# A change to a kernel

A Trainium2 kernel in raw Bass. Each change is traced through the code before it is run; then its result is given, and at the end why.

## The inputs

From the reference program:

~~~python
D_MODEL = 1024
BATCH = 1
SEQ = 512
DEPTH = 2
DEC_BATCH = 8
DEC_SEQ = 1
PAST_LEN = 2048
PAGE_SIZE = 128
PLE_DIM = 256
N_MIXERS = 2
N_A = (DEPTH + 1) // 2
N_B = DEPTH // 2
EPS = 1e-6
ML_HEADS = 4
ML_DV = D_MODEL // ML_HEADS
ML_DK = ML_DV // 2
ML_CHUNK = 64
ML_HK = ML_HEADS * ML_DK
ML_IN = 2 * ML_HK + 2 * D_MODEL + 2 * ML_HEADS
FORGET_BIAS = 3.0
SW_HEADS = 16
SW_KV_HEADS = 4
SW_HD = D_MODEL // SW_HEADS
SW_GROUP = SW_HEADS // SW_KV_HEADS
WINDOW = 128
SW_BLOCK = WINDOW
SW_IN = (SW_HEADS + 2 * SW_KV_HEADS) * SW_HD
ROPE_THETA = 10000.0
D_FF = 2816
CONV_W = 3
kernel_name = "hybrid_mlstm_swa_convffn_decode_step"
_drawn_inputs = setup_inputs
def setup_inputs(seed: int = 0) -> dict:
    key = jax.random.key(seed)
    ks = iter(jax.random.split(key, 32))
    def nrm(shape, scale=1.0):
        return jax.random.normal(next(ks), shape, jnp.float32) * scale
    nbuf = min(WINDOW, PAST_LEN)
    D = D_MODEL
    return {
        "x_prompt": nrm((BATCH, SEQ, D)),
        "x_sample": nrm((DEC_BATCH, DEC_SEQ, D)),
        "p_prompt": nrm((DEPTH, BATCH, SEQ, PLE_DIM)),
        "p_sample": nrm((DEPTH, DEC_BATCH, DEC_SEQ, PLE_DIM)),
        "state_mlstm_C": nrm((N_A, DEC_BATCH, ML_HEADS, ML_DK, ML_DV)),
        "state_mlstm_n": nrm((N_A, DEC_BATCH, ML_HEADS, ML_DK)),
        "state_mlstm_m": nrm((N_A, DEC_BATCH, ML_HEADS)),
        "cache_swa_k": nrm((N_B, DEC_BATCH, nbuf, SW_KV_HEADS, SW_HD)),
        "cache_swa_v": nrm((N_B, DEC_BATCH, nbuf, SW_KV_HEADS, SW_HD)),
        "state_conv": nrm((DEPTH, DEC_BATCH, CONV_W - 1, 2 * D_FF)),
        "g_pre_mix": 1.0 + nrm((DEPTH, D), 0.02),
        "g_post_mix": 1.0 + nrm((DEPTH, D), 0.02),
        "g_pre_ffn": 1.0 + nrm((DEPTH, D), 0.02),
        "g_post_ffn": 1.0 + nrm((DEPTH, D), 0.02),
        "g_ple": 1.0 + nrm((DEPTH, D), 0.02),
        "ml_w_in": nrm((N_A, D, ML_IN), D ** -0.5),
        "ml_b_gate": nrm((N_A, 2 * ML_HEADS), 0.1) + jnp.repeat(jnp.array([0.0, FORGET_BIAS], jnp.float32), ML_HEADS),
        "ml_w_out": nrm((N_A, D, D), D ** -0.5),
        "sw_w_in": nrm((N_B, D, SW_IN), D ** -0.5),
        "sw_sinks": nrm((N_B, SW_HEADS), 0.5),
        "sw_w_out": nrm((N_B, SW_HEADS * SW_HD, D), (SW_HEADS * SW_HD) ** -0.5),
        "ffn_w_up": nrm((DEPTH, D, 2 * D_FF), D ** -0.5),
        "ffn_conv_w": nrm((DEPTH, CONV_W, 2 * D_FF), CONV_W ** -0.5),
        "ffn_conv_b": nrm((DEPTH, 2 * D_FF), 0.02),
        "ffn_w_down": nrm((DEPTH, D_FF, D), D_FF ** -0.5),
        "ple_w_proj": nrm((DEPTH, PLE_DIM, D), PLE_DIM ** -0.5),
        "ple_w_gate": nrm((DEPTH, D, D), D ** -0.5),
    }
def setup_inputs(seed=0):
    import zlib
    import numpy as np
    out = dict(_drawn_inputs(seed))
    spreads = {}
    factors = {'g_post_ffn': 3.377, 'g_ple': 200.0, 'sw_sinks': 8.0}
    for name, (base, spread) in spreads.items():
        noise = np.random.default_rng([zlib.crc32(name.encode()), seed]).standard_normal(out[name].shape)
        drawn = base * np.exp(spread * noise) if base else spread * noise
        out[name] = __import__('jax').numpy.asarray(drawn.astype(out[name].dtype))
    for name, factor in factors.items():
        out[name] = (out[name] * factor).astype(out[name].dtype)
    return out
~~~

## The kernel

This version passes the check below. Parts that the changes do not touch are left out, as marked.

~~~python
from contextlib import ExitStack
import concourse.bass as bass
from concourse import mybir
F32 = mybir.dt.float32
F32R = mybir.dt.float32r
ALU = mybir.AluOpType
ACT = mybir.ActivationFunctionType
AXX = mybir.AxisListType.X
P = 128
D = 1024
KT = D // P
SEQ, DEC = 512, 8
# ... lines 13 to 19 left out
HD = 64
# ... lines 21 to 23 left out
PAST, WINDOW, THETA = 2048, 128, 10000.0
# ... lines 25 to 33 left out
STAGES = [("kv", 13, KT), ("qo", 12, KT), ("mout", KT, KT),
# ... lines 35 to 38 left out
COUNT = {name: n for name, n, _ in STAGES}
# ... lines 40 to 43 left out
for _s in ORDER:
    CHUNK0[_s] = _c
    for _k in range(COUNT[_s]):
# ... lines 47 to 58 left out
for _s in ORDER:
# ... lines 60 to 64 left out
    elif _s[:2] != "pw":
        _r += COUNT[_s]
# ... lines 67 to 73 left out
XSET = {"kv": 0, "mout": KT, "up0": 2 * KT, "ple0": 4 * KT, "qkv": 6 * KT, "sout": 7 * KT, "up1": 8 * KT,
        "ple1": 10 * KT}
SQ0 = {"kv": 0, "up0": KT, "ple0": 3 * KT, "up1": 5 * KT, "ple1": 7 * KT}
ADD0 = {"mout": 0, "down0": 2 * KT, "sout": 4 * KT, "down1": 6 * KT}
ROOT = {("kv", 0): 1, ("mout", 0): 2, ("mout", 1): 3, ("down0", 0): 4, ("down0", 1): 5, ("qkv", 0): 6,
# ... lines 79 to 82 left out
C_IDENT, C_ONES, C_CAUSAL, C_PERM, C_BAND = 0, P, 2 * P, 3 * P, 4 * P
# ... lines 84 to 86 left out
C_ALL = C_EYE + DEC * DEC
# ... lines 88 to 90 left out
        self.eng, self.sem, self.n = eng, sem, 0
# ... lines 92 to 97 left out
def build(nc, g):
    with ExitStack() as ctx:
# ... lines 100 to 114 left out
        def sem(name):
            return ctx.enter_context(nc.semaphore(name))
# ... lines 117 to 124 left out
        wH, wL, raw = [], [], []
        def weight_slot(i, region):
            wH.append(region(f"wH{i}", [P, blocks[i] * P], F32R))
            where = region.top
            wL.append(region(f"wL{i}", [P, blocks[i] * P], F32R))
            raw.append(at(f"raw{i}", [P, blocks[i] * P], where))
# ... lines 131 to 142 left out
        const = sb("const", [P, C_ALL])
# ... lines 144 to 147 left out
        ident = const[:, C_IDENT:C_IDENT + P]
        ones = const[:, C_ONES:C_ONES + P]
        causal = const[:, C_CAUSAL:C_CAUSAL + P]
        perm = const[:, C_PERM:C_PERM + P]
        band = const[:, C_BAND:C_BAND + 2 * P]
        sel = const[0:NH, C_SEL:C_SEL + NH * P].rearrange("k (h m) -> k h m", h=NH)
        hot = const[:, C_HOT:C_HOT + NH * NH].rearrange("p (h m) -> p h m", h=NH)
        three = const[:, C_THREE:C_THREE + DEC]
        eye = const[:, C_EYE:C_EYE + DEC * DEC]
# ... lines 157 to 220 left out
        assert sw.top >= em.top and after_px + KT * T * 4 <= extra_at
        kc = sw("kc", [P, DEC, 2, WINDOW + 1])
        vc = sw("vc", [P, DEC, NKV * HD])
        cos_t = sw("cos_t", [P, T])
        sin_t = sw("sin_t", [P, T])
        qpad = sw("qpad", [P, DEC * 2, P])
        vnew = sw("vnew", [DEC, NKV * HD])
        sinks = sw("sinks", [P, NQ + 1])
        identR = sw("identR", [P, P], F32R)
        bandR = sw("bandR", [P, 2 * P], F32R)
        sm = sw("sm", [P, 2, 4, 4])
        sp = sw("sp", [P, WINDOW + 1])
        spd = sw("spd", [P, P])
        spT = sw("spT", [P, 2 * P])
        sst = sw("sst", [P, 8])
        tile = [psum(f"tile{k}", [P, 2, 512]) for k in range(2)]
        sums = psum("sums", [P, 2, 512])
        side = psum("side", [P, 2, 512])
# ... lines 239 to 244 stand in the diff
        s_acc, s_ss, s_root, s_rootp = sem("acc_done"), sem("sum_ready"), sem("root_ready"), sem("pre_root_ready")
        s_yr, s_dve, s_act = sem("y_read"), sem("dve_step"), sem("act_step")
        s_ma, s_pw, s_pwr = sem("first_half_done"), sem("p_product"), sem("p_product_read")
        s_cps = sem("c_prompt_stored")
        s_cw, s_pv0, s_ca, s_cc = sem("conv_in"), sem("conv_past"), sem("conv_first"), sem("conv_done")
        s_silu, s_gated, s_hh, s_hid = sem("silu_done"), sem("gated"), sem("hid_high"), sem("hid_ready")
        s_x_rest = sem("x_rest_in")
        s_zero, s_stok, s_st_t = sem("stacks_zero"), sem("num_rows"), sem("num_turned")
        s_c1, s_update, s_added = sem("conv_second"), sem("update_ready"), sem("update_added")
        s_pad, s_p, s_ph, s_pr = sem("pad_zero"), sem("p_in"), sem("p_high"), sem("p_ready")
        s_sig, s_side = sem("sigmoid_done"), sem("side_read")
        s_psq = sem("ple_square")
        s_out = sem("stored")
        s_st, s_nabs, s_ln, s_rows, s_rexp = (sem("state_in"), sem("gate_abs"), sem("gate_ln"),
                                              sem("rows_ready"), sem("rows_exp"))
        s_cols, s_dml, s_wcol, s_bcr = sem("cols_ready"), sem("col_shift"), sem("wcol_ready"), sem("cols_read")
        s_turn, s_trd, s_tra, s_tsr = sem("turned"), sem("turn_read_dve"), sem("turn_read_act"), sem("turn_samples")
        s_mb, s_diag, s_expd, s_score, s_prob = (sem("m_spread"), sem("diag_ready"), sem("decay_ready"),
# ... lines 263 to 281 left out
        def tokens(q):
            return slice(q * HT, (q + 1) * HT)
        def ahead(stage, k):
            while k >= COUNT[stage]:
                stage, k = ORDER[ORDER.index(stage) + 1], k - COUNT[stage]
            return stage, k
        def depth(c):
            return next(DEPTHK[s] for s in reversed(ORDER) if CHUNK0[s] <= c)
        def halves(ap):
            return ap.rearrange("p (q t) -> p q t", q=2)
        def bank(stage, c):
            if stage[:2] == "up":
                return side if c == 2 else tile[c % 2 if c < SPLIT else (c + 1) % 2]
            if stage[:4] == "down":
                return tile[(c + 1) % 2]
            if stage[:3] == "ple":
                return side if c == 2 else tile[(c + 1) % 2 if c < SPLIT else c % 2]
            return tile[(READ0[stage] + c) % 2 if stage in ("kv", "qo") else c % 2]
        def unit_bank(c, q):
            n = (KT * q + c) % 4
            return tile[n // 2][:, n % 2, 0:HT]
# ... lines 303 to 309 stand in the diff
                    sp.wait_ge(s_mm, BEFORE[c] + 1)
                if stage == "mout" and k == NRING:
                    sp.wait_ge(s_snum, DEC)
                if stage == "mout" and k == NRING + 1:
                    sp.wait_ge(s_num, NH)
                    for b in range(2):
                        sp.wait_ge(s_cst[b], 16 * DEC // 2)
                if stage == "mout" and k == NRING + 2:
                    sp.wait_ge(s_cps, 16)
                    sp.wait_ge(s_afin, NH + 1)
                if stage == "sout" and k == NRING:
                    sp.wait_ge(s_pv, 4 * NB)
                    sp.wait_ge(s_satt, 1)
# ... lines 323 to 333 stand in the diff
        def _(pool):
            nc.gpsimd.memset(eps[:], EPS).then_inc(s_eps, 1)
            nc.gpsimd.memset(kst[:].bitcast(F32), 0.0).then_inc(s_zero, 1)
            nc.gpsimd.memset(vst3[:].bitcast(F32), 0.0).then_inc(s_zero, 1)
# ... lines 338 to 343 stand in the diff
            pool.dma_start(prev[:], g.conv_prev[0]).then_inc(s_cw, 16)
            pool.dma_start(g.conv_old, g.conv_prev[:, :, :, 1, :]).then_inc(s_out, 16)
            pool.dma_start(g.v_s[0:WINDOW - 1], g.vc_in[1:WINDOW]).then_inc(s_out, 16)
            stored = 2
            for b in range(DEC):
                pool.wait_ge(s_cnew, b + 1)
                pool.dma_start(g.c_s[b], cring[:, b % 2]).then_inc(s_cst[b % 2], 16)
                if b + 2 < DEC:
                    pool.wait_ge(s_cst[b % 2], 16 * (b // 2 + 1))
                    pool.wait_ge(s_snum, b + 1)
                    pool.dma_start(cring[:, b % 2], g.c_in[b + 2]).then_inc(s_cin[b % 2], 16)
            pool.wait_ge(s_prod, 1)
            pool.dma_start(g.n_s, nst[:]).then_inc(s_out, 16)
            pool.wait_ge(s_rows, 1)
            pool.dma_start(g.m_all, mout[:]).then_inc(s_out, 16)
            pool.wait_ge(s_cfr, NH)
            pool.dma_start(g.c_p, cfin[:]).then_inc(s_cps, 16)
            stored += 2
            for b in range(2):
# ... lines 363 to 398 left out
        def turned_to(i):
            if i < NH:
                return ktok[:, :, i, :], ktoks[:, i, :]
            n, half = divmod(i - NH, 2)
            return vtok[:, :, n, half * P:half * P + P], vtoks[:, n, half * P:half * P + P]
# ... lines 404 to 406 left out
        def _(act):
            chain = Chain(act, s_act)
            def high(stage, k):
                c = CHUNK0[stage] + k
                j, n = SLOT[c], depth(c) * P
                act.wait_ge(s_raw[j], 16 * USED[c])
                nc.scalar.activation(wH[j][:, 0:n], raw[j][:, 0:n], ACT.Copy).then_inc(s_high, 1)
# ... lines 414 to 424 left out
            def inputs(stage, k, q, layer, norm):
                act.wait_ge(s_added, ADD0[POST[stage]] + KT * q + k + 1)
                nc.scalar.activation(xH[:, k, tokens(q)], h[:, k, tokens(q)], ACT.Copy,
                                     scale=gains[:, layer, norm, k:k + 1]).then_inc(s_xh, 1)
                if k >= 2:
                    act.wait_ge(s_squ, SQ0[stage] + KT * q + k - 1)
                nc.scalar.activation(sq[:, k % 2, tokens(q)], h[:, k, tokens(q)], ACT.Square).then_inc(s_sq, 1)
            def y_unit(stage, y, c, q):
                if stage[:4] == "down":
                    if q == 0:
                        act.wait_ge(s_ma, MA0[stage] + 1)
                    else:
                        act.wait_ge(s_mm, CHUNK0[stage] + COUNT[stage])
                    src, k, acc0 = bank(stage, c)[:, q, 0:HT], c, ACC0[stage] + 1
                else:
                    if q == 0:
                        act.wait_ge(s_ma, MA0[stage] + c + 1)
                    else:
                        act.wait_ge(s_mm, CHUNK0[stage] + c + 1)
                    src, k, acc0 = unit_bank(c, q), c, ACC0[stage] + 1 + (KT - 1) * q
                nc.scalar.activation(y[:, k, tokens(q)], src, ACT.Copy)
# ... lines 446 to 457 stand in the diff
                    act.wait_ge(s_squ, k - 1)
                nc.scalar.activation(sq[:, k % 2, :], h[:, k, :], ACT.Square).then_inc(s_sq, 1)
            high("kv", 1)
            act.wait_ge(s_squ, KT)
            act.wait_ge(s_eps, 1)
            nc.scalar.activation(halves(rstd[:]), sums[:, :, 0:HT], ACT.Sqrt, bias=eps[:, 0:1],
                                 scale=1.0 / D).then_inc(s_root, 1)
            for c in range(COUNT["kv"]):
                high(*ahead("kv", c + 2))
                if c == 0:
                    act.wait_ge(s_nabs, 1)
                    chain.link(nc.scalar.activation(u[0:NH, 1, 0:T], u[0:NH, 1, 0:T], ACT.Exp))
                    nc.scalar.activation(u[0:NH, 1, 0:T], u[0:NH, 1, 0:T], ACT.Ln, bias=1.0).then_inc(s_ln, 1)
            act.wait_ge(s_rows, 1)
            nc.scalar.activation(erow, brow[:], ACT.Exp, scale=-1.0).then_inc(s_rexp, 1)
            nc.scalar.activation(srow[:], srow[:], ACT.Exp).then_inc(s_rexp, 1)
            for i in range(1, 3 * NH, 2):
                act.wait_ge(s_turn, i + 1)
                nc.scalar.activation(turned_to(i)[0], side[:, 1, :].rearrange("p (b c) -> p b c", b=NB),
                                     ACT.Copy).then_inc(s_tra, 1)
            act.wait_ge(s_dml, 1)
            nc.scalar.activation(wcol[:], wcol[:], ACT.Exp).then_inc(s_wcol, 1)
            for c in range(COUNT["qo"]):
                high(*ahead("qo", c + 2))
# ... lines 482 to 485 left out
            high("mout", 2)
# ... lines 487 to 501 left out
            for k in range(KT):
                act.wait_ge(s_afin, k // 2 + 2)
                nc.scalar.activation(xH[:, k, :], o_tile(k), ACT.Copy).then_inc(s_xh, 1)
            def feed_forward(layer, mixer, y):
# ... lines 506 to 508 left out
                for c in range(KT):
                    if c + NRING < KT:
                        high(mixer, c + NRING)
# ... lines 512 to 520 left out
                high(up, 0)
# ... lines 522 to 524 left out
                high(up, 1)
# ... lines 526 to 528 left out
                high(up, 2)
# ... lines 530 to 536 left out
                for k in range(KT):
                    inputs(up, k, 1, layer, G_PRE_FFN)
                    if k in (2, 5):
                        high(up, 3 + k // 4)
                pre_root(up, 1)
                def hid_high(p):
                    act.wait_ge(s_gated, FT * layer + p + 1)
                    nc.scalar.activation(touch[:], eps[:], ACT.Copy)
                    nc.scalar.activation(hidH[:, p, :], cv[:], ACT.Copy).then_inc(s_hh, 1)
                for c in range(UP):
                    if c >= SPLIT:
                        high(*ahead(up, c + 2))
# ... lines 549 to 560 left out
                for c in range(COUNT[down] - 2):
                    high(down, c + 2)
                    if c == 4:
                        act.wait_ge(s_p, 16 * (layer + 1))
                        nc.scalar.activation(pH[:], pin[:], ACT.Copy).then_inc(s_ph, 1)
                    if c % 2:
# ... lines 567 to 569 left out
                        nc.scalar.activation(halves(y_down[:, k, :]), src, ACT.Copy)
# ... lines 571 to 573 left out
                high(pw, 0)
                load_sqrt()
                def p_copy(j):
                    for q in range(2):
# ... lines 578 to 581 left out
                        nc.scalar.activation(pwo[:, j, tokens(q)], side[:, q, 0:HT], ACT.Copy).then_inc(s_pwr, 1)
# ... lines 583 to 588 left out
                high(pw, 1)
# ... lines 590 to 597 left out
                high(ple, 0)
# ... lines 599 to 604 left out
                p_copy(6)
                pre_root(ple, 0)
                p_copy(7)
                for k in range(KT):
                    ple_input(k, 1)
                    if k in (2, 6):
                        high(ple, 1 + k // 4)
                pre_root(ple, 1)
                for c in range(KT):
                    act.wait_ge(s_read, READ0[ple] + c + 1)
                    nc.scalar.activation(sg[c % 2], sg[c % 2], ACT.Sigmoid).then_inc(s_sig, 1)
                    if layer + 1 < NL:
                        act.wait_ge(s_h, KT * layer + c + 1)
                        nc.scalar.activation(pxH[:, c, :], h[:, c, :], ACT.Copy,
                                             scale=gains[:, layer + 1, G_PRE_MIX, c:c + 1]).then_inc(s_xh, 1)
                        if c >= 2:
                            act.wait_ge(s_acc, ACC0["qkv"] + c)
                        nc.scalar.activation(sq[:, c % 2, :], h[:, c, :], ACT.Square).then_inc(s_psq, 1)
                    if c + 3 < KT or (layer + 1 < NL and c + 3 < KT + 2):
# ... lines 624 to 630 stand in the diff
            for c in range(COUNT["qkv"]):
                high(*ahead("qkv", c + 2))
                if c == 0:
                    act.wait_ge(s_ss, SUM["qkv", 0])
                    nc.scalar.activation(halves(rstd[:]), sums[:, :, 0:HT], ACT.Sqrt, bias=eps[:, 0:1],
                                         scale=1.0 / D).then_inc(s_root, 1)
            def exps(gi):
                w0 = P if gi < 4 else 0
                act.wait_ge(s_z, gi + 1)
                if gi >= 2:
                    act.wait_ge(s_tu, gi - 1)
                k = gi % 2
                for c in range(4):
                    nc.scalar.activation(soft[:, k, c, w0:], tile[k][:, c // 2, (c % 2) * 2 * P + w0:(c % 2 + 1) * 2 * P],
                                         ACT.Exp, bias=sm[:, k, 0, c:c + 1], scale=QK_SCALE,
                                         accum_out=sm[:, k, 3, c:c + 1])
                nc.scalar.activation(sm[:, k, 2, :], sm[:, k, 1, :], ACT.Exp).then_inc(s_soft, 1)
            def turn_read(gi):
# ... lines 649 to 652 left out
                nc.scalar.activation(softT[:, gi % 2, 0:2, lo * P:].rearrange("p c (b t) -> p c b t", t=P),
                                     side[:, 0, :].rearrange("p (c b t) -> p c b t", c=2, b=2)[:, :, lo:, :],
                                     ACT.Copy).then_inc(s_tua, 1)
            def att_read(gi):
                n, gp = divmod(gi, 4)
                act.wait_ge(s_pv, gi + 1)
                nc.scalar.activation(att[:, 2 * gp:2 * gp + 2, n * P:n * P + P],
                                     sums[:, gi % 2, 0:2 * P].rearrange("p (c t) -> p c t", c=2),
                                     ACT.Copy).then_inc(s_or, 1)
            groups = 4 * NB
            def x_high(gp):
                act.wait_ge(s_or, groups - 4 + gp + 1)
                act.wait_ge(s_satt, 1)
                for k in (2 * gp, 2 * gp + 1):
                    nc.scalar.activation(xH[:, k, :], att[:, k, :], ACT.Copy).then_inc(s_xh, 1)
            exps(0)
            for gi in range(groups):
# ... lines 670 to 674 left out
                if gi == 0:
                    act.wait_ge(s_sz, 1)
                    nc.scalar.activation(sp[:], sums[:, 0, 2 * P:3 * P + 1], ACT.Exp, bias=sst[:, 1:2],
                                         scale=QK_SCALE, accum_out=sst[:, 3:4]).then_inc(s_se, 1)
                    nc.scalar.activation(sst[:, 4:5], sst[:, 2:3], ACT.Exp).then_inc(s_se, 1)
                if gi == 2:
                    high("sout", 2)
# ... lines 682 to 687 left out
        def _(pe):
            def product(c, w, x, k, out, first, last):
                wh, wl = (t[SLOT[c]][:, w * P:w * P + P] for t in (wH, wL))
# ... lines 691 to 697 left out
            def half_product(c, w, x, k, q, out, first, last):
                wh, wl = (t[SLOT[c]][:, w * P:w * P + P] for t in (wH, wL))
# ... lines 700 to 702 left out
            def weights_ready(c):
                pe.wait_ge(s_low, c + 1)
            def chunk(stage, k0, x, fresh=False):
                c = CHUNK0[stage] + k0
                weights_ready(c)
# ... lines 708 to 717 left out
                elif r + k0 >= 2:
                    pe.wait_ge(s_read, r + k0 - 1)
            def square_sum(stage, q, k):
                pe.wait_ge(s_sq, SQ0[stage] + KT * q + k + 1)
                if k == 0:
                    pe.wait_ge(s_root, ROOT[POST[stage], q])
                nc.tensor.matmul(sums[:, q, 0:HT], ones, sq[:, k % 2, tokens(q)], start=(k == 0), stop=(k == KT - 1)
                                 ).then_inc(s_squ, 1)
            def y_sum(stage, q):
                n = KT - 1 if stage[:4] == "down" else (KT - 1) * (q + 1)
                pe.wait_ge(s_acc, ACC0[stage] + 1 + n)
                if q == 0:
                    pe.wait_ge(s_root, ROOT[stage, 0] - 1)
                    if stage[:4] == "down":
                        pe.wait_ge(s_rootp, PREROOT["up" + stage[4], 1])
                nc.tensor.matmul(sums[:, q, 0:HT], ones, acc[:, tokens(q)], start=True, stop=False)
                pe.wait_ge(s_yr, YREAD0[stage] + (KT * (q + 1) if stage[:4] != "down" else KT + q))
                nc.tensor.matmul(sums[:, q, 0:HT], ones, sq[:, (KT - 1) % 2, tokens(q)], start=False, stop=True
# ... lines 736 to 743 stand in the diff
                for q in range(2):
                    ms = nc.tensor.matmul(sums[:, q, 0:HT], ones, sq[:, k % 2, tokens(q)],
                                          start=(k == 0), stop=(k == KT - 1))
                ms.then_inc(s_squ, 1)
            mm.then_inc(s_mm, 1)
            for c in range(1, COUNT["kv"]):
                free_after("kv", c)
                chunk("kv", c, X)
            for i in range(3 * NH):
                if i == 0:
                    pe.wait_ge(s_read, READ0["qo"])
                    pe.wait_ge(s_root, 1)
                if i >= 2:
                    pe.wait_ge(s_trd if i % 2 == 0 else s_tra, i // 2)
                if i >= 4 and i % 4 == 0:
                    pe.wait_ge(s_tsr, i // 4)
                nc.tensor.transpose(sums[0:DEC, 0, (i % 4) * P:(i % 4 + 1) * P], kvq[:, i, SEQ:T], ident)
                for b in range(NB):
# ... lines 762 to 767 stand in the diff
            nc.tensor.matmul(sums[0:DEC, 1, 16:16 + NH], srow[:, 1, :], ident[0:NH, 0:NH], start=True, stop=True)
            for n in range(NH):
                nc.tensor.matmul(sums[:, 1, 32 + 24 * n:56 + 24 * n], sel[:, n, :],
                                 srow[:].rearrange("k a b -> k (a b)"), start=True, stop=True)
                mm = nc.tensor.matmul(sums[:, 1, 128 + n:129 + n], sel[:, n, :], mrow[:, SEQ - 1:SEQ],
                                      start=True, stop=True)
            mm.then_inc(s_cols, 1)
            def memory_query(b):
                pe.wait_ge(s_cnew, b + 1)
                for n in range(NH):
                    mm = nc.tensor.matmul(sums[0:DEC, n // 2, (n % 2) * DV:(n % 2 + 1) * DV], qmask[:, b % 2, n, :],
                                          cring[:, b % 2, n, :], start=b == 0 and n % 2 == 0, stop=b == DEC - 1,
                                          skip_group_check=True)
                mm.then_inc(s_snum, 1)
            def sample_products(b):
                if b == 0:
                    pe.wait_ge(s_tra, 3 * NH // 2)
                else:
# ... lines 786 to 793 left out
            for c in range(COUNT["qo"]):
# ... lines 795 to 821 left out
            def values(n):
# ... lines 823 to 828 left out
                for j in range(NB):
                    w = SEQ - j * P
                    pj = prob[:, n % 2, at0:at0 + w]
                    for half in range(2):
                        nc.tensor.matmul(side[:, half, j * P:SEQ], vtok[:, j, n, half * P:half * P + P], pj,
# ... lines 834 to 859 left out
            def mixer_units(stage, q, between):
                for k0 in range(KT):
                    c, n = CHUNK0[stage] + k0, KT * q + k0
                    if q == 0:
                        weights_ready(c)
# ... lines 865 to 873 left out
            def first_half(stage, c, freed, k_last=KT):
                weights_ready(CHUNK0[stage] + c)
# ... lines 876 to 890 left out
            def feed_forward(layer, mixer):
# ... lines 892 to 920 left out
                for k0 in range(KT - 1):
                    for part in range(2):
                        c = d0 + 2 * k0 + part
                        if k0 == 0:
                            pe.wait_ge(s_hid, FT * layer + (part + 1) * DKH)
                        weights_ready(c)
                        if part == 0:
# ... lines 928 to 931 left out
                        for k in range(DKH):
                            mm = product(c, k, hid, part * DKH + k, bank(down, k0), k == 0 and part == 0,
                                         k == DKH - 1 and part == 1)
                        mm.then_inc(s_mm, 1)
                pe.wait_ge(s_yr, YREAD0[down] + KT - 2)
                for q in range(2):
                    out = bank(down, KT - 1)[:, q, 0:HT]
                    for part in range(2):
                        c = d0 + 2 * (KT - 1) + part
                        if q == 0:
                            weights_ready(c)
                        for k in range(DKH):
                            mm = half_product(c, k, hid, part * DKH + k, q, out, k == 0 and part == 0,
                                              k == DKH - 1 and part == 1)
                            if q == 1 and part == 0 and k == 3:
# ... lines 947 to 953 left out
                for j in range(KT):
                    c, jj = CHUNK0[pw] + j // 4, j % 4
                    if jj == 0:
                        weights_ready(c)
# ... lines 958 to 991 left out
            for c in range(COUNT["qkv"]):
# ... lines 993 to 1002 left out
            rotate(COUNT["qkv"] - 1)
# ... lines 1004 to 1012 left out
            def window_scores(gi):
# ... lines 1014 to 1021 left out
                for half in range(2):
                    for i in range(2):
                        ti = 2 * gp + i
                        r = slice(HD * half, HD * half + HD)
                        mm = nc.tensor.matmul(tile[gi % 2][:, half, i * 2 * P + lo * P:(i + 1) * 2 * P],
# ... lines 1027 to 1041 left out
            def weigh(gi):
# ... lines 1043 to 1054 left out
                for c in range(4):
                    half, i = divmod(c, 2)
                    ti = 2 * gp + i
                    head = 2 * (ti // 4) + half
                    for b in range(lo, 2):
                        mm = nc.tensor.matmul(sums[HD * half:HD * half + HD, gi % 2, i * P:i * P + P],
# ... lines 1061 to 1071 left out
            def sample_turn():
                pe.wait_ge(s_spn, 2)
                pe.wait_ge(s_or, 2)
                nc.tensor.transpose(sums[:, 1, 2 * P:3 * P], sp[:, 0:P], ident)
# ... lines 1076 to 1102 left out
        def _(dve):
            chain = Chain(dve, s_dve)
            def low(stage, k):
                c = CHUNK0[stage] + k
                j, n = SLOT[c], depth(c) * P
                dve.wait_ge(s_high, c + 1)
                nc.vector.tensor_tensor(wL[j][:, 0:n], raw[j][:, 0:n], wH[j][:, 0:n].bitcast(F32),
                                        ALU.subtract).then_inc(s_low, 1)
# ... lines 1111 to 1116 left out
            def x_low(stage, k, q, layer, norm):
                dve.wait_ge(s_xh, XSET[stage] + KT * q + k + 1)
                nc.vector.scalar_tensor_tensor(out=xL[:, k, tokens(q)], in0=h[:, k, tokens(q)],
                                               scalar=gains[:, layer, norm, k:k + 1],
                                               in1=xH[:, k, tokens(q)].bitcast(F32), op0=ALU.mult, op1=ALU.subtract
# ... lines 1122 to 1137 left out
                return step
            def scaled_read(stage, c, dst, rows=P):
                dve.wait_ge(s_mm, CHUNK0[stage] + c + 1)
                nc.vector.tensor_tensor(halves(dst), bank(stage, c)[0:rows, :, 0:HT],
                                        halves(rstd[0:rows, :]), ALU.mult).then_inc(s_read, 1)
                dve.wait_ge(s_read, READ0[stage] + c + 1)
            def first_read(stage, c, dst):
                dve.wait_ge(s_ma, MA0[stage] + c + 1)
                nc.vector.tensor_tensor(dst[:, tokens(0)], bank(stage, c)[:, 0, 0:HT], rstd[:, tokens(0)], ALU.mult)
            def second_read(stage, c, dst):
                dve.wait_ge(s_mm, CHUNK0[stage] + c + 1)
                nc.vector.tensor_tensor(dst[:, tokens(1)], bank(stage, c)[:, 1, 0:HT], rstd[:, tokens(1)], ALU.mult
                                        ).then_inc(s_read, 1)
                dve.wait_ge(s_read, READ0[stage] + c + 1)
            def add_unit(stage, c, q):
                dve.wait_ge(s_yr, YREAD0[stage] + KT * q + c + 1)
                dve.wait_ge(s_acc, ACC0[stage] + 1 + (KT - 1) * q + c)
                nc.vector.tensor_tensor(acc[:, tokens(q)], acc[:, tokens(q)], sq[:, c % 2, tokens(q)], ALU.add
# ... lines 1156 to 1165 stand in the diff
                                               ).then_inc(s_xr, 1)
            low("kv", 1)
            one_over("kv", 0, rstd[:])
            fg, ig, ea = u[0:NH, 0, 0:T], cv[0:NH, :], u[0:NH, 1, 0:T]
            def kv_gates():
                    scaled_read("kv", 0, cg[0:GATE2 + NH, :], GATE2 + NH)
                    dve.wait_ge(s_gb, 16)
                    chain.did(nc.vector.tensor_scalar(ig, cg[0:NH, :], gbias[0:NH, 0:1], None, ALU.add))
                    chain.link(nc.vector.tensor_scalar(fg, cg[GATE2:GATE2 + NH, :],
                                                       gbias[GATE2:GATE2 + NH, 0:1], None, ALU.add))
                    nc.vector.scalar_tensor_tensor(out=ea, in0=fg, scalar=-1.0, in1=fg, op0=ALU.mult, op1=ALU.min
                                                   ).then_inc(s_nabs, 1)
            def kv_rows():
                dve.wait_ge(s_const, 16)
                dve.wait_ge(s_ln, 1)
                chain.link(nc.vector.scalar_tensor_tensor(out=fg, in0=fg, scalar=0.0, in1=ea, op0=ALU.min,
                                                          op1=ALU.subtract))
                chain.link(nc.vector.tensor_tensor_scan(out=brow[:], data0=ones[0:NH, 0:1].to_broadcast([NH, SEQ]),
                                                        data1=fg[:, 0:SEQ], initial=0.0, op0=ALU.mult, op1=ALU.add))
                chain.link(nc.vector.tensor_tensor(ig[:, 0:SEQ], ig[:, 0:SEQ], brow[:], ALU.subtract))
# ... lines 1186 to 1192 left out
                chain.did(nc.vector.tensor_tensor(srow[:, 0, :], srow[:, 0, :], mout[:, 1:], ALU.subtract))
                chain.did(nc.vector.tensor_tensor(srow[:, 1, :], ig[:, SEQ:T], mout[:, 1:], ALU.subtract))
                nc.vector.tensor_scalar(srow[:, 2, :], mout[:, 1:], -1.0, None, ALU.mult).then_inc(s_rows, 1)
            for c in range(COUNT["kv"]):
                if c == 0:
                    kv_gates()
                else:
                    scaled_read("kv", c, kvq[:, c - 1, :])
                low(*ahead("kv", c + 2))
# ... lines 1202 to 1218 left out
            nc.vector.tensor_tensor(wcol[:], acol[:], rs[:, 0, 0:NH].unsqueeze(1).to_broadcast([P, NB, NH]),
                                    ALU.subtract).then_inc(s_dml, 1)
# ... lines 1221 to 1224 left out
            for rows in (slice(0, DEC), slice(32, 32 + DEC)):
                chain.did(nc.vector.tensor_scalar(kst[rows], ktoks[:], 1.0, None, ALU.mult))
            for rows in (slice(0, DEC), slice(64, 64 + DEC)):
                chain.did(nc.vector.tensor_scalar(vst3[rows], vtoks[:], 1.0, None, ALU.mult))
            dve.wait_ge(s_dve, chain.n)
            chain.did(nc.vector.tensor_tensor(kst[64:64 + DEC], ktoks[:], kst[0:DEC].bitcast(F32), ALU.subtract))
            chain.link(nc.vector.tensor_tensor(vst3[32:32 + DEC], vtoks[:], vst3[0:DEC].bitcast(F32), ALU.subtract))
            def mask(b):
                if b >= 2:
                    dve.wait_ge(s_outer, b - 1)
                nc.vector.tensor_scalar(vmask[:, b % 2], vst3[:].bitcast(F32), three[0:STACK, b:b + 1],
                                        None, ALU.mult).then_inc(s_vm, 1)
            def new_memory(b):
                if b + 1 < DEC:
                    mask(b + 1)
                dve.wait_ge(s_outer, b + 1)
                if b >= 2:
                    dve.wait_ge(s_snum, b - 1)
                nc.vector.tensor_tensor(qmask[:, b % 2], kvq[:, 3 * NH:4 * NH, SEQ:T],
                                        eye[:, b * DEC:(b + 1) * DEC].unsqueeze(1).to_broadcast([P, NH, DEC]),
                                        ALU.mult)
                dve.wait_ge(s_cin[b % 2], 16 * (b // 2 + 1))
                for n in range(NH):
                    last = nc.vector.scalar_tensor_tensor(
# ... lines 1249 to 1254 stand in the diff
                low(*ahead("qo", c + 2))
                if c >= NH:
                    new_memory(c - NH)
            low("mout", 2)
            wold, wnew = sbc[:, :, 0, :], sbc[:, :, 1, :]
            chain.did(nc.vector.tensor_tensor(nst[:], nst[:], wold, ALU.mult))
            chain.link(nc.vector.tensor_tensor(ntmp[:, 0], kvq[:, 0:NH, SEQ:T], wnew, ALU.mult))
            chain.link(nc.vector.tensor_tensor(nst[:], nst[:], ntmp[:, 0], ALU.add))
            nc.vector.tensor_tensor(ntmp[:, 0], nst[:], kvq[:, 3 * NH:4 * NH, SEQ:T], ALU.mult).then_inc(s_prod, 1)
            dve.wait_ge(s_snum, DEC)
            nc.vector.tensor_copy(stok[:].rearrange("b (q c) -> b q c", q=2), sums[0:DEC, :, :]).then_inc(s_stok, 1)
            dve.wait_ge(s_qns, 1)
            flat_rs = rs[:].rearrange("p n b -> p (n b)")
            chain.link(nc.vector.tensor_scalar(flat_rs, side[:, 1, 0:NH * DEC], DK_SCALE, None, ALU.mult))
            chain.link(nc.vector.scalar_tensor_tensor(out=flat_rs, in0=flat_rs, scalar=-1.0, in1=flat_rs,
                                                      op0=ALU.mult, op1=ALU.max))
            chain.link(nc.vector.tensor_tensor(rs[:], rs[:], sbc[:, :, 2, :], ALU.max))
            chain.link(nc.vector.reciprocal(rs[:], rs[:]))
            dve.wait_ge(s_st_t, 1)
            for half in range(2):
                chain.did(nc.vector.tensor_tensor(
                    stmp[:, :, half, :], side[:, 0, 0:KT * DEC].rearrange("p (n e b) -> p n e b", n=NH, e=2)[:, :, half, :],
# ... lines 1277 to 1290 left out
            def weights(n):
# ... lines 1292 to 1311 left out
            weights(0)
            diag(1)
            final_weights(0)
            for n in range(NH):
                if n + 1 < NH:
                    weights(n + 1)
                dve.wait_ge(s_num, n + 1)
                for half in range(2):
                    o = kvq[:, NH + 2 * n + half, 0:SEQ]
                    last = nc.vector.tensor_tensor(o, side[:, half, :], o, ALU.mult)
# ... lines 1322 to 1333 left out
            def o_low(k):
                dve.wait_ge(s_xh, XSET["mout"] + k + 1)
                nc.vector.tensor_tensor(xL[:, k, :], o_tile(k), xH[:, k, :].bitcast(F32), ALU.subtract).then_inc(s_xr, 1)
# ... lines 1337 to 1347 left out
            def feed_forward(layer, mixer, y):
                up, down, pw, ple = f"up{layer}", f"down{layer}", f"pw{layer}", f"ple{layer}"
                for c in range(KT):
                    if c + NRING < KT:
                        low(mixer, c + NRING)
# ... lines 1353 to 1370 left out
                low(up, 0)
# ... lines 1372 to 1374 left out
                low(up, 1)
# ... lines 1376 to 1379 left out
                low(up, 2)
# ... lines 1381 to 1385 left out
                for k in range(KT + 2):
# ... lines 1387 to 1389 left out
                    if k == 5:
                        low(up, 3)
                low(up, 4)
# ... lines 1393 to 1415 left out
                def hid_low(p):
                    dve.wait_ge(s_hh, FT * layer + p + 1)
                    nc.vector.tensor_tensor(hidL[:, p, :], cv[:], hidH[:, p, :].bitcast(F32), ALU.subtract
                                            ).then_inc(s_hid, 1)
                for c in range(UP):
                    read_up(c)
                    if c >= SPLIT:
                        low(*ahead(up, c + 2))
# ... lines 1424 to 1426 left out
                for c in range(COUNT[down] - 2):
                    low(down, c + 2)
                    if c == 4:
                        dve.wait_ge(s_ph, layer + 1)
                        nc.vector.tensor_tensor(pL[:], pin[:], pH[:].bitcast(F32), ALU.subtract).then_inc(s_pr, 1)
# ... lines 1432 to 1436 left out
                low(pw, 0)
                step = residual(down, ple, y_down, layer, G_POST_FFN, G_PLE)
                one_over(down, 0, cg[:, tokens(0)])
                for k in range(KT + 2):
                    step(k, 0)
                    if k == 2:
                        low(pw, 1)
                    if k == 6:
                        low(ple, 0)
                one_over(down, 1, cg[:, tokens(1)])
                for k in range(KT + 2):
# ... lines 1448 to 1450 left out
                    if k == 3:
                        low(ple, 1)
                    if k == 6:
                        first_read(ple, 0, sg[0])
                    if k == 7:
                        low(ple, 2)
# ... lines 1457 to 1465 left out
                for c in range(KT):
                    (scaled_read if c > 1 else second_read)(ple, c, sg[c % 2])
                    if c and c + 2 < (KT if last else KT + 2):
                        low(*ahead(ple, c + 2))
# ... lines 1470 to 1474 left out
                    if not last:
# ... lines 1476 to 1478 left out
                        nc.vector.scalar_tensor_tensor(out=pxL[:, c, :], in0=h[:, c, :],
                                                       scalar=gains[:, layer + 1, G_PRE_MIX, c:c + 1],
                                                       in1=pxH[:, c, :].bitcast(F32), op0=ALU.mult, op1=ALU.subtract
# ... lines 1482 to 1495 left out
            for c in range(COUNT["qkv"]):
                if c == 0:
                    low("qkv", 2)
                    one_over("qkv", 0, rstd[:])
                scaled_read("qkv", c, vs[:, c, :] if c < 2 else u[:, c % 2, 0:T])
                if c:
                    low(*ahead("qkv", c + 2))
                if c >= 3:
                    rope(c - 1)
            rope(COUNT["qkv"] - 1)
# ... lines 1506 to 1515 left out
            for ti in range(KT):
                G, j = divmod(ti, 4)
                for half in range(2):
                    r = slice(HD * half, HD * half + HD)
                    c0 = G * P + G * 8 + half * 4 + j
# ... lines 1521 to 1525 left out
            def sample_shift():
# ... lines 1527 to 1530 left out
                nc.vector.tensor_tensor(sst[:, 2:3], sst[:, 1:2], nsink, ALU.subtract).then_inc(s_sz, 1)
            def sample_normalise():
# ... lines 1533 to 1535 left out
                nc.vector.tensor_scalar(sp[:], sp[:], sst[:, 6:7], None, ALU.mult).then_inc(s_spn, 1)
                dve.wait_ge(s_spn, 1)
                nc.vector.tensor_scalar(spd[:], ident, sp[:, WINDOW:WINDOW + 1], None, ALU.mult).then_inc(s_spn, 1)
# ... lines 1539 to 1547 left out
            def sample_attention():
                dve.wait_ge(s_spv, 1)
                chain.link(nc.vector.tensor_tensor(cv[:, 0:P], cv[:, 0:P], sums[:, 0, 2 * P:3 * P], ALU.add))
                for half in range(2):
                    r = slice(HD * half, HD * half + HD)
                    for G in range(2):
                        last = nc.vector.tensor_copy(att[r, 4 * G:4 * G + 4, SEQ:T],
                                                     c4[r, :, G, 4 * half:4 * half + 4].rearrange("p b j -> p j b"))
                last.then_inc(s_satt, 1)
            def shift(gi):
# ... lines 1558 to 1568 left out
                nc.vector.tensor_tensor(sm[:, k, 1, :], sm[:, k, 0, :], ns, ALU.subtract).then_inc(s_z, 1)
# ... lines 1570 to 1588 left out
            def x_low_att(gp):
                for k in (2 * gp, 2 * gp + 1):
                    dve.wait_ge(s_xh, XSET["sout"] + k + 1)
                    nc.vector.tensor_tensor(xL[:, k, :], att[:, k, :], xH[:, k, :].bitcast(F32), ALU.subtract
                                            ).then_inc(s_xr, 1)
            shift(0)
            for gi in range(groups):
# ... lines 1596 to 1599 left out
                if gi == 2:
                    low("sout", 2)
# ... lines 1602 to 1617 left out
def _constants(np):
# ... lines 1619 to 1622 left out
    c[:, C_CAUSAL:C_CAUSAL + P] = np.where(r[None, :] >= r[:, None], 0.0, NEG)
# ... lines 1624 to 1632 left out
    half = HD // 2
    inv = np.float32(THETA) ** (-np.arange(half, dtype=np.float32) / np.float32(half))
    pos = np.concatenate([np.arange(SEQ), np.full(DEC, PAST)]).astype(np.float32)
    ang = inv.astype(np.float32)[r % half][:, None] * pos[None, :]
    sign = np.where(r % HD < half, -1.0, 1.0).astype(np.float32)[:, None]
    return c, np.cos(ang).astype(np.float32), (np.sin(ang) * sign).astype(np.float32)
def kernel(**inputs):
# ... lines 1640 to 1651 left out
    kv = [gates] + seq(hk, NH) + seq(2 * hk, KT)
    qo = seq(0, NH) + seq(2 * hk + D, KT)
    order = [(2 * G + half) * NG + j for G in range(2) for j in range(NG) for half in range(2)]
# ... lines 1655 to 1657 left out
    data = {
        "w_kv": _weight_chunks(np, w_in, kv), "w_qo": _weight_chunks(np, w_in, qo),
# ... lines 1660 to 1693 left out
    groups = [order[4 * gp + 2 * i + half] for gp in range(NQ // 4) for half in range(2) for i in range(2)]
    data["sinks"] = np.ascontiguousarray(np.concatenate(
        [np.broadcast_to(sk[groups], (P, NQ)), np.tile(sk, DEC)[:, None]], axis=1))
    data["const"], data["cos_t"], data["sin_t"] = _constants(np)
# ... lines 1698 to 1705 left out
    aps["weights"] = {s: aps[f"w_{s}"] for s in ORDER}
# ... lines 1707 to 1723 left out
~~~

## The check

Each version is built for the chip and then run in the instruction-level simulator with its race detector on. The run must end, and the outputs must be finite and agree with the reference within bounds. A version can fail by a data race, a semaphore race, a deadlock, NaN or inf, wrong values, a read of memory that it has not written, or a refusal by the build. The simulator fills memory that was never written with NaN and refuses most reads of bytes that still belong to an earlier tile.

## Change 1, to the kernel above

~~~diff
--- before.py
+++ after.py
@@ -239,6 +239,8 @@
         s_const, s_x, s_gain, s_gb = sem("const_in"), sem("x_in"), sem("gain_in"), sem("gate_bias_in")
         s_raw = [sem(f"weights_in{k}") for k in range(NRING + NEXTRA)]
         s_high, s_low = sem("weights_high"), sem("weights_low")
+        s_x_mid, s_const_rest = sem("x_middle_in"), sem("const_rest_in")
+        s_raw0, s_high0, s_low0 = sem("first_weights_in"), sem("first_weights_high"), sem("first_weights_low")
         s_mm, s_read = sem("chunk_done"), sem("tile_read")
         s_eps, s_h = sem("eps_set"), sem("embedding_added")
         s_xh, s_xr, s_sq, s_squ = sem("x_high"), sem("x_ready"), sem("squared"), sem("squares_summed")
@@ -303,7 +305,12 @@
         @block.sync
         def _(sp):
             sp.dma_start(h[:, 0:2, :], g.x[:, 0:2, :]).then_inc(s_x, 16)
+            sp.dma_start(raw[0][:, 0:KT // 2 * P], g.weights["kv"][0, :, 0:KT // 2 * P]).then_inc(s_raw0, 16)
             sp.dma_start(gains[:], g.gains).then_inc(s_gain, 16)
+            sp.dma_start(raw[0][:, KT // 2 * P:KT * P], g.weights["kv"][0, :, KT // 2 * P:KT * P]).then_inc(s_raw[0], 16)
+            sp.dma_start(const[:, 0:C_CAUSAL], g.const[:, 0:C_CAUSAL]).then_inc(s_const, 16)
+            sp.dma_start(h[:, 2:5, :], g.x[:, 2:5, :]).then_inc(s_x_mid, 16)
+            sp.dma_start(h[:, 5:KT, :], g.x[:, 5:KT, :]).then_inc(s_x_rest, 16)
             def load(stage, k):
                 c = CHUNK0[stage] + k
                 if BEFORE[c] is not None:
@@ -323,11 +330,10 @@
                     sp.wait_ge(s_out, 16 * STORED_L0)
                 sp.dma_start(raw[SLOT[c]][:, 0:DEPTHK[stage] * P], g.weights[stage][k]).then_inc(s_raw[SLOT[c]], 16)
             for stage in ORDER:
-                for k in range(COUNT[stage]):
+                for k in range(1 if stage == "kv" else 0, COUNT[stage]):
                     load(stage, k)
-                    if stage == "kv" and k == 0:
-                        sp.dma_start(const[:], g.const).then_inc(s_const, 16)
-                        sp.dma_start(h[:, 2:KT, :], g.x[:, 2:KT, :]).then_inc(s_x_rest, 16)
+                    if stage == "kv" and k == 1:
+                        sp.dma_start(const[:, C_CAUSAL:], g.const[:, C_CAUSAL:]).then_inc(s_const_rest, 16)
         def update(k):
             return cv[:, k % 2 * HT:(k % 2 + 1) * HT]
         @block.gpsimd
@@ -338,6 +344,8 @@
             pool.dma_start(gbias[0:GATE2 + NH, :], g.gate_bias).then_inc(s_gb, 16)
             pool.dma_start(minit[:], g.m_in).then_inc(s_st, 16)
             pool.dma_start(nst[:], g.n_in).then_inc(s_st, 16)
+            pool.wait_ge(s_x_rest, 16)
+            pool.wait_ge(s_raw[1], 16)
             for b in range(2):
                 pool.dma_start(cring[:, b], g.c_in[b]).then_inc(s_cin[b], 16)
             pool.dma_start(convw[:], g.convw[0]).then_inc(s_cw, 16)
@@ -446,12 +454,22 @@
                 if k >= 2:
                     act.wait_ge(s_acc, acc0 + k - 1)
                 nc.scalar.activation(sq[:, k % 2, tokens(q)], src, ACT.Square).then_inc(s_yr, 1)
-            act.wait_ge(s_x, 16)
-            high("kv", 0)
+            def first_high(half):
+                act.wait_ge(s_raw[0] if half else s_raw0, 16)
+                part = slice(half * KT // 2 * P, (half + 1) * KT // 2 * P)
+                nc.scalar.activation(wH[0][:, part], raw[0][:, part], ACT.Copy).then_inc(s_high if half else s_high0, 1)
+            act.wait_ge(s_gain, 16)
             for k in range(KT):
+                if k == 1:
+                    first_high(0)
                 if k == 2:
+                    first_high(1)
+                if k == 0:
+                    act.wait_ge(s_x, 16)
+                if k == 2:
+                    act.wait_ge(s_x_mid, 16)
+                if k == 5:
                     act.wait_ge(s_x_rest, 16)
-                act.wait_ge(s_gain, 16)
                 nc.scalar.activation(xH[:, k, :], h[:, k, :], ACT.Copy,
                                      scale=gains[:, 0, G_PRE_MIX, k:k + 1]).then_inc(s_xh, 1)
                 if k >= 2:
@@ -624,7 +642,7 @@
                         high(*ahead(ple, c + 3))
             feed_forward(0, "mout", y_ml)
             act.wait_ge(s_swc, 16 * 5)
-            act.wait_ge(s_const, 16)
+            act.wait_ge(s_const_rest, 16)
             nc.scalar.activation(identR[:], ident, ACT.Copy).then_inc(s_swk, 1)
             nc.scalar.activation(bandR[:], band, ACT.Copy).then_inc(s_swk, 1)
             load_sqrt()
@@ -736,8 +754,10 @@
                                  ).then_inc(s_ss, 1)
             pe.wait_ge(s_const, 16)
             X = (xH, xL)
-            weights_ready(0)
+            pe.wait_ge(s_low0, 1)
             for k in range(KT):
+                if k == KT // 2:
+                    weights_ready(0)
                 pe.wait_ge(s_xr, k + 1)
                 mm = product(0, k, X, k, bank("kv", 0), k == 0, k == KT - 1)
                 pe.wait_ge(s_sq, k + 1)
@@ -762,6 +782,7 @@
                     mm = nc.tensor.transpose(side[:, i % 2, b * P:b * P + P], kvq[:, i, b * P:b * P + P], ident)
                 mm.then_inc(s_turn, 1)
             pe.wait_ge(s_rexp, 2)
+            pe.wait_ge(s_const_rest, 16)
             for b in range(NB):
                 nc.tensor.matmul(sums[:, 1, NH * b:NH * b + NH], cv[0:NH, b * P:b * P + P], ident[0:NH, 0:NH],
                                  start=True, stop=True)
@@ -1156,10 +1177,18 @@
                                         ).then_inc(s_acc, 1)
             def clear_acc():
                 nc.vector.memset(acc[:], 0.0).then_inc(s_acc, 1)
+            def first_low(half):
+                dve.wait_ge(s_high if half else s_high0, 1)
+                part = slice(half * KT // 2 * P, (half + 1) * KT // 2 * P)
+                nc.vector.tensor_tensor(wL[0][:, part], raw[0][:, part], wH[0][:, part].bitcast(F32), ALU.subtract
+                                        ).then_inc(s_low if half else s_low0, 1)
             dve.wait_ge(s_x, 16)
             dve.wait_ge(s_gain, 16)
-            low("kv", 0)
             for k in range(KT):
+                if k == 1:
+                    first_low(0)
+                if k == 2:
+                    first_low(1)
                 dve.wait_ge(s_xh, k + 1)
                 nc.vector.scalar_tensor_tensor(out=xL[:, k, :], in0=h[:, k, :], scalar=gains[:, 0, G_PRE_MIX, k:k + 1],
                                                in1=xH[:, k, :].bitcast(F32), op0=ALU.mult, op1=ALU.subtract
@@ -1249,6 +1278,7 @@
                         out=cring[:, b % 2, n, :], in0=cring[:, b % 2, n, :], scalar=sbc[:, n, 0, b:b + 1],
                         in1=side[:, n // 2, (n % 2) * DV:(n % 2 + 1) * DV], op0=ALU.mult, op1=ALU.add)
                 last.then_inc(s_cnew, 1)
+            dve.wait_ge(s_const_rest, 16)
             mask(0)
             for c in range(COUNT["qo"]):
                 scaled_read("qo", c, kvq[:, c + 3 * NH if c < NH else c, :])
~~~

### Trace

1. The hunks in order.
 - New semaphores: `s_x_mid`, `s_const_rest`, `s_raw0`, `s_high0`, `s_low0`.
 - Sync preamble: chunk 0 arrives in two halves (`s_raw0`, `s_raw[0]`), const columns 0:C_CAUSAL on `s_const`, and h as 0:2, 2:5, 5:8.
 - Sync loop: kv starts at k = 1, and the const tail goes on `s_const_rest` after it.
 - Pool: two waits before the `cring` loads.
 - ACT: `first_high` in halves, with waits moved in the k loop.
 - ACT before `identR`: `s_const` becomes `s_const_rest`.
 - PE chunk 0: `s_low0`, then `weights_ready(0)` at k = 4.
 - PE before the column transposes: wait on `s_const_rest`.
 - DVE: `first_low` in halves.
 - DVE before `mask(0)`: wait on `s_const_rest`.

2. Slice bounds. KT = 8 and P = 128. `half * KT // 2 * P` gives 0 and 512; `(half + 1) * KT // 2 * P` gives 512 and 1024. The DMA halves are 0:512 and 512:1024, so halves and slices match. Kv depth is KT, so together they cover what `low("kv", 0)` covered.

3. Does writing wL half 0 damage raw half 1? `raw` is placed at `where`, the start of wL, so raw and wL share bytes at the same offsets. `first_low(0)` writes bytes of columns 0:512, after reading raw there elementwise. The ACT read of those columns precedes it through `s_high0`. The second DMA and `first_high(1)` touch only 512:1024. Disjoint, so no overlap.

4. Semaphore counts. `s_raw[0]` gets 16 from the second half only, as `USED[0]` = 1 would expect; the first half is on `s_raw0`. `s_high` rises to 1 at `first_high(1)`, and `high("kv", 1)` makes it 2. `s_low` behaves the same way. The later `high` and `low` waits of `c + 1` stay true. When `s_low` is 1, half 0 is already waited for through `s_low0`. PE products k = 0..3 read columns up to 512; k = 4 waits for `s_low` >= 1 and reads from 512. A reload of slot 0 needs `s_mm`, raised after all eight products, so both DMAs and both ACT and DVE uses come before it.

5. Can the interleaving lock up?
 - ACT k = 0: h and square. k = 1: `first_high(0)`, xH, square. k = 2: `first_high(1)`, `s_x_mid`, xH, then a wait for `s_squ` >= 1.
 - PE k = 0 needs `s_low0`, `s_xr` 1 and `s_sq` 1. DVE k = 0 gives `s_xr` 1, and DVE k = 1 runs `first_low(0)` from `s_high0`, which ACT raised at k = 1. So `s_squ` reaches 1.
 - DVE k = 2 runs `first_low(1)` after ACT's `first_high(1)`, which stands before that wait.
 - PE k = 4 needs it. ACT k = 5 needs `s_squ` 4, from PE k = 3; ACT k = 7 needs 6, from PE k = 5. No cycle appears.

6. h reads. ACT k = 0, 1 come after `s_x`; k = 2..4 after `s_x_mid`; k = 5..7 after `s_x_rest`. DVE reads h[k] only after `s_xh` >= k + 1, raised by an ACT instruction that itself followed the DMA. The gain wait stands once before the loop. Each slice has an owner before its first read.

7. Const tail. The first DMA holds columns 0:256, which are `ident` and `ones`.
 - PE square sums use `ones` and the turns use `ident`, both after `s_const`. `sel[:, n, :]` comes after the new `s_const_rest` wait.
 - DVE `kv_rows` reads only `ones`. `three` and `eye` in `mask` and `new_memory` follow the new wait before `mask(0)`; `causal` uses in the diag code come later on DVE.
 - DVE lines 1202 to 1218 and 1221 to 1224 are left out; nothing printed there reads the tail.

8. ACT no longer waits for `s_const` but reads `ident` for `identR`. Could that read be unordered with the first const DMA? ACT waited for `s_squ` >= KT long before, and those PE matmuls follow `pe.wait_ge(s_const, 16)`. The Trainium skill says data has landed once the full increment of 16 is in, so the chain holds. `band` is covered by `s_const_rest`.

9. Pool waits. `s_x_rest` comes from a sync DMA issued with no wait ahead. `s_raw[1]` >= 16 needs a load into slot 1; chunk 1 is the natural one, though the SLOT table is left out. Sync's load of chunk 1 needs nothing from the `cring` loads as far as printed, so Pool proceeds. Can a different increment meet the wait? The Trainium skill warns that two in-flight DMAs sharing a semaphore can fill each other's count. The next load into slot 1 must follow the product of its former chunk, hence ACT's full wait on the first load; only one is in flight. The wait can only see complete data, and Pool does not read raw anyway. `s_raw[0]`, likewise, never has two in flight.

10. Later Pool work is merely delayed. `cring` consumers wait on `s_cin`, conv consumers on `s_cw`. DVE's first `cring` use is in the qo stage, and Pool's two waits end in the kv stage, so no loop forms.

11. Arithmetic is unchanged: same products, same order of k, same start and stop flags. Five semaphores are added against the 256 on the core, of which some are reserved; the total is not fully printed, but the visible list is below.

12. Weighing: the riskiest new access is ACT's `ident` read without its own `s_const` wait, closed by `act.wait_ge(s_squ, KT)`. Next is the unseen const-tail reader on DVE, with no printed sign of one. No fault is established, so the forecast is a pass.

Verdict before the run: it passes the check (chance of passing: 85 in 100).

### Result

The version passed the check.

## Why change 1 passed

A near version failed with a semaphore race:

~~~text
SemaphoreRace: DVE (I-13780) waits for semaphore $101 x_in >= 16, which can be met by SP (I-151) (incremented it to 16) and also by SP (I-156) (incremented it to 32): on hardware the wait may pass after either.
~~~

From that version to this one (the hunks that bear on the fault; 3 others are left out):

~~~diff
--- before.py
+++ after.py
@@ -240,4 +240,5 @@
         s_raw = [sem(f"weights_in{k}") for k in range(NRING + NEXTRA)]
         s_high, s_low = sem("weights_high"), sem("weights_low")
+        s_x_mid, s_const_rest = sem("x_middle_in"), sem("const_rest_in")
         s_raw0, s_high0, s_low0 = sem("first_weights_in"), sem("first_weights_high"), sem("first_weights_low")
         s_mm, s_read = sem("chunk_done"), sem("tile_read")
@@ -309,5 +310,5 @@
             sp.dma_start(raw[0][:, KT // 2 * P:KT * P], g.weights["kv"][0, :, KT // 2 * P:KT * P]).then_inc(s_raw[0], 16)
             sp.dma_start(const[:, 0:C_CAUSAL], g.const[:, 0:C_CAUSAL]).then_inc(s_const, 16)
-            sp.dma_start(h[:, 2:5, :], g.x[:, 2:5, :]).then_inc(s_x, 16)
+            sp.dma_start(h[:, 2:5, :], g.x[:, 2:5, :]).then_inc(s_x_mid, 16)
             sp.dma_start(h[:, 5:KT, :], g.x[:, 5:KT, :]).then_inc(s_x_rest, 16)
             def load(stage, k):
@@ -333,5 +334,5 @@
                     load(stage, k)
                     if stage == "kv" and k == 1:
-                        sp.dma_start(const[:, C_CAUSAL:], g.const[:, C_CAUSAL:]).then_inc(s_const, 16)
+                        sp.dma_start(const[:, C_CAUSAL:], g.const[:, C_CAUSAL:]).then_inc(s_const_rest, 16)
         def update(k):
             return cv[:, k % 2 * HT:(k % 2 + 1) * HT]
@@ -464,6 +465,8 @@
                 if k == 2:
                     first_high(1)
-                if k in (0, 2):
-                    act.wait_ge(s_x, 16 if k == 0 else 32)
+                if k == 0:
+                    act.wait_ge(s_x, 16)
+                if k == 2:
+                    act.wait_ge(s_x_mid, 16)
                 if k == 5:
                     act.wait_ge(s_x_rest, 16)
~~~

The place most easily broken is the set of input DMAs that `sp` issues with no wait between them. `h[:, 0:2, :]` increments `s_x`, and `h[:, 2:5, :]` follows a few instructions later. In the near version the second also incremented `s_x`. DVE's `dve.wait_ge(s_x, 16)` then had two possible sources, which the message names: SP I-151 to 16 and SP I-156 to 32. I-156 is likely the `h[:, 2:5, :]` load. The message states the fault: the wait may pass after either increment. An increment that a wait does not count is safe when it is ordered after the wait or after the increments that the wait counts; here the second was ordered after neither. The DMA page gives the chip's reason: each of up to 16 engines adds its share, so part counts of two transfers in flight can fill 16 before the first has landed.

Here `.then_inc(s_x_mid, 16)` gives the middle part its own semaphore, and ACT waits on it at k == 2. `s_x` has one printed increment, so 16 means `h[:, 0:2, :]` is in. DVE reads h[2] onward only behind `s_xh`.

The const tail had the same shape: `s_const` was raised twice, while `pe.wait_ge(s_const, 16)` waited for the first part. `s_const_rest` separates them. That pair was not reported by the near run. The split weights likewise use `s_raw0` and `s_raw[0]`.

The trace in hindsight. The forecast was right. Steps 4, 6 and 9 decided it: every half or part has its own count, and step 9 cites the shared-semaphore hazard. Step 9 applied it only to `s_raw`, though; no step asked why `s_x` and `s_const` needed separate partners, which is the risk the near run exposes. Step 12 ranked the `ident` read highest instead. Step 4's reload order and step 9's use of slot 1 rest on left-out tables, and step 7's placing of the `causal` reads on left-out lines. The pass settles these for the simulator only, along with the doubt about an unseen reader of the const tail.

To carry over. When one load is split into DMAs issued with no wait between them, check that each part whose arrival is awaited separately has its own semaphore, and that each old wait still names the part it needs.
